# A change to a kernel

A Trainium2 kernel in raw Bass. Each change is traced through the code before it is run; then its result is given, and at the end why.

## The inputs

From the reference program:

~~~python
D_MODEL = 1024
BATCH = 1
SEQ = 1024
DEPTH = 2
DEC_BATCH = 8
DEC_SEQ = 1
PAST_LEN = 2048
PAGE_SIZE = 128
N_A = DEPTH // 2
N_B = DEPTH - N_A
GLA_HEADS = 4
GLA_DK = D_MODEL // 2 // GLA_HEADS
GLA_DV = (3 * D_MODEL // 4) // GLA_HEADS
GLA_QK = GLA_HEADS * GLA_DK
GLA_V = GLA_HEADS * GLA_DV
GLA_RANK = 16
GLA_TAU = 16.0
GLA_CHUNK = 64
HEAD_DIM = 64
DIL_KV_HEADS = 4
DIL_PAIRS = ((128, 1), (512, 4), (2048, 16))
N_GROUPS = len(DIL_PAIRS)
WIN_MAX = max(w for w, _ in DIL_PAIRS)
B_Q = N_GROUPS * DIL_KV_HEADS * HEAD_DIM
B_KV = DIL_KV_HEADS * HEAD_DIM
MEM_TOKENS = 256
MEM_HEADS = 4
MEM_Q = MEM_HEADS * HEAD_DIM
A_SPLITS = [GLA_QK, 2 * GLA_QK, 2 * GLA_QK + GLA_V, 2 * GLA_QK + 2 * GLA_V,
            2 * GLA_QK + 2 * GLA_V + GLA_RANK]
A_IN = 2 * GLA_QK + 2 * GLA_V + GLA_RANK + MEM_Q
A_OUT = GLA_V + MEM_Q
B_IN = B_Q + MEM_Q
B_OUT = B_KV + MEM_Q
D_FF = -(-8 * D_MODEL // (3 * 256)) * 256
ROPE_THETA = 10000.0
EPS = 1e-6
def setup_inputs(seed: int = 0) -> dict:
    key = jax.random.key(seed)
    ks = iter(jax.random.split(key, 32))
    def nrm(shape, scale):
        return jax.random.normal(next(ks), shape, jnp.float32) * scale
    def gain(shape):
        return 1.0 + nrm(shape, 0.05)
    win_rows = min(WIN_MAX, PAST_LEN)
    return {
        "x_prompt": nrm((BATCH, SEQ, D_MODEL), 1.0),
        "x_sample": nrm((DEC_BATCH, DEC_SEQ, D_MODEL), 1.0),
        "state_gla": nrm((N_A, DEC_BATCH, GLA_HEADS, GLA_DK, GLA_DV), 0.5),
        "cache_win_k": nrm((DEC_BATCH, win_rows, DIL_KV_HEADS, HEAD_DIM), 1.0),
        "cache_win_v": nrm((DEC_BATCH, win_rows, DIL_KV_HEADS, HEAD_DIM), 1.0),
        "cache_mem_k": nrm((DEPTH, DEC_BATCH, MEM_TOKENS, MEM_HEADS, HEAD_DIM), 1.0),
        "cache_mem_v": nrm((DEPTH, DEC_BATCH, MEM_TOKENS, MEM_HEADS, HEAD_DIM), 1.0),
        "mem_prompt": nrm((BATCH, MEM_TOKENS, D_MODEL), 1.0),
        "norm1": gain((DEPTH, D_MODEL)),
        "norm2": gain((DEPTH, D_MODEL)),
        "a_w_in": nrm((N_A, D_MODEL, A_IN), D_MODEL ** -0.5),
        "a_w_gate2": nrm((N_A, GLA_RANK, GLA_QK), GLA_RANK ** -0.5),
        "a_b_gate": nrm((N_A, GLA_QK), 0.1),
        "a_g_onorm": gain((N_A, GLA_DV)),
        "a_w_out": nrm((N_A, A_OUT, D_MODEL), A_OUT ** -0.5),
        "kv_norm": gain((D_MODEL,)),
        "w_kv": nrm((D_MODEL, 2 * B_KV), D_MODEL ** -0.5),
        "g_k": gain((HEAD_DIM,)),
        "b_w_in": nrm((N_B, D_MODEL, B_IN), D_MODEL ** -0.5),
        "b_g_q": gain((N_B, HEAD_DIM)),
        "b_w_out": nrm((N_B, B_OUT, D_MODEL), B_OUT ** -0.5),
        "mem_norm": gain((DEPTH, D_MODEL)),
        "w_mem_kv": nrm((DEPTH, D_MODEL, 2 * MEM_Q), D_MODEL ** -0.5),
        "g_mem_q": gain((DEPTH, HEAD_DIM)),
        "g_mem_k": gain((DEPTH, HEAD_DIM)),
        "w_ffn_gu": nrm((DEPTH, D_MODEL, 2 * D_FF), D_MODEL ** -0.5),
        "w_ffn_down": nrm((DEPTH, D_FF, D_MODEL), D_FF ** -0.5),
    }
def setup_inputs(seed=0):
    import zlib
    import numpy as np
    out = dict(_drawn_inputs(seed))
    spreads = {}
    factors = {'b_g_q': 8.0, 'g_mem_q': 8.0}
    for name, (base, spread) in spreads.items():
        noise = np.random.default_rng([zlib.crc32(name.encode()), seed]).standard_normal(out[name].shape)
        drawn = base * np.exp(spread * noise) if base else spread * noise
        out[name] = __import__('jax').numpy.asarray(drawn.astype(out[name].dtype))
    for name, factor in factors.items():
        out[name] = (out[name] * factor).astype(out[name].dtype)
    return out
~~~

## The kernel

This version passes the check below. Parts that the changes do not touch are left out, as marked.

~~~python
from contextlib import ExitStack
import numpy as np
import concourse.bass as bass
from concourse import mybir
F32 = mybir.dt.float32
F32R = mybir.dt.float32r
BF16 = mybir.dt.bfloat16
U8 = mybir.dt.uint8
ACT = mybir.ActivationFunctionType
ALU = mybir.AluOpType
AX = mybir.AxisListType
P = 128
D = 1024
KT = D // P
SEQ, NB = 1024, 8
T = SEQ + NB
CH = T // 3
NCH = 3
MEM = 256
HD = 64
# ... lines 21 to 26 left out
WSLOT = 3
NSTAGE = 5
NWIN = 129
GROUPS = ((P, 1), (512, 4), (2048, 16))
A_M, A_R, A_Q, A_K, A_V, A_G = range(0, 2), (2,), range(3, 7), range(7, 11), range(11, 17), range(17, 23)
NA_IN = 23
B_M, B_K, B_Q, B_V = range(0, 2), range(2, 4), range(4, 10), range(10, 12)
NB_IN = 12
NB_NORM = 30
# ... lines 36 to 45 left out
NG = 68
def chunk(c):
    return slice(c * CH, (c + 1) * CH)
# ... lines 49 to 53 left out
def last_added(order, c):
    return order.index((KT - 1 if c < NCH - 1 else KT - 2, c))
# ... lines 56 to 70 left out
def turned_pieces(rows, g, c):
    lo, n = c * CH, min(CH, SEQ - c * CH)
    out = []
    if g == 1:
        for nb in range(2):
            a, b = max(lo, 512 * nb), min(lo + n, 512 * nb + 512)
            if a < b:
                into = rows[:, 512 * nb:512 * nb + 512].rearrange("p (r m) -> p r m", r=4)[:, :, (a - 512 * nb) // 4:(b - 512 * nb) // 4]
                out.append((into, lambda v, a=a, b=b: v[:, a - lo:b - lo].rearrange("p (m r) -> p r m", r=4)))
    else:
        into = rows[:, 0:SEQ].rearrange("p (c m) -> p c m", c=8)[:, :, lo // 8:(lo + n) // 8]
        out.append((into, lambda v: v[:, 0:n].rearrange("p (m c) -> p c m", c=8)))
    if n < CH:
        out.append((rows[:, SEQ:T], lambda v: v[:, n:CH]))
    return out
def key_blocks(g, blk):
    before = {0: blk - 1 if blk >= 1 else None, 1: blk - 4 if blk >= 4 else None, 2: None}[g]
# ... lines 88 to 94 left out
def trunk_program(nc, x_d, mem_d, w_d, cst_d, lvl_d, tri_d, gain_d, gate2_d, rope_d, state_d,
# ... lines 96 to 98 left out
    with ctx:
# ... lines 100 to 105 left out
        ROW = T * 4
# ... lines 107 to 115 left out
        O_C = O_H + KT * ROW
        cst = at("cst", [P, NCST], O_C)
        ident, ones, head_ones = cst[:, 0:128], cst[:, 128:256], cst[:, 256:384]
        swap = cst[:, 384:512]
        smp_col = cst[:, 512:520]
        smp_head = cst[:, 520:776].rearrange("p (t m) -> p t m", t=2)
        gain = at("gain", [P, NG], O_C + 4128)
# ... lines 123 to 125 left out
        turn_in = at("turn_in", [P, 2, CH], O_C + 15360)
        zero = at("zero", [P, 1], O_C + 18112)
        O_L = O_C + 18144
# ... lines 129 to 166 left out
        rope = at("rope", [P, 2, T], O_L + 8 * ROW)
# ... lines 168 to 217 left out
        banks = [bank(i) for i in range(8)]
# ... lines 219 to 229 left out
        s_xt, s_hi, s_lo = sem("normed"), sem("hi_made"), sem("split")
        s_mm = sem("products")
        s_ev = sem("evacuated")
# ... lines 233 to 252 left out
        s_rope, s_rsw, s_rc, s_rs_ = (sem("rope_" + n) for n in ("landed", "swapped", "cos", "sin_and_sum"))
# ... lines 254 to 268 left out
        NORM_A1, NORM_A2, NORM_KV, NORM_B2 = (1 + 3 * i for i in range(4))
# ... lines 270 to 283 left out
        STEPS_A, STEPS_B, STEPS_AO = steps_of(NA_IN), steps_of(NB_IN), tiles_by_chunk(5)
# ... lines 285 to 296 left out
        def place_b(t, c):
            if (t, c) in STAGED:
                return stage[:, STAGED.index((t, c)) % NSTAGE]
            return dest_b(t)[0][:, chunk(c)]
        HEAD_B = [(place_b(t, c), dest_b(t)[1], c) for t, c in STEPS_B[:NB_NORM]]
        ROPE_B = [i for i, (t, c) in enumerate(STEPS_B[:NB_NORM]) if t not in B_M]
        ROPE_STAGED = [ROPE_B.index(STEPS_B.index(tc)) for tc in STAGED]
        HN_B = 10
        def rope_done(i):
            return HN_B + ROPE_B[i] + 1
        def ropes_before(n):
            return sum(1 for i in ROPE_B if i < n)
# ... lines 309 to 317 left out
        EV_KV = 8 + 3 * NA_IN
        EV_END = EV_KV + 3 * NB_IN
# ... lines 320 to 323 left out
        def own_columns(turned):
            return bass.AP(turned.tensor, turned.offset, [[512, P], [40, 4], [4, 2], [1, 4]])
# ... lines 326 to 340 left out
        def norm_half(n, half):
            return 2 * n + half
# ... lines 343 to 349 left out
        def _(sp):
# ... lines 351 to 372 left out
            def gates_in(hh):
                half = slice(HD * (hh % 2), HD * (hh % 2) + HD)
                rows = g_rows[hh // 3]
                sp.dma_start(rows[:, 0], g_spill[:, hh]).then_inc(s_gland, 16)
                sp.dma_start(rows[half, 1], g_spill[half, 4 + hh // 2]).then_inc(s_gland, 16)
# ... lines 378 to 417 left out
        def _(pool):
# ... lines 419 to 452 left out
            def widened(wide, rows):
                for m in range(2):
                    v = wide[:]
                    nc.gpsimd.tensor_copy(bass.AP(v.tensor, v.offset + P * m + m, [[2 * P * H, P], [2 * P, H], [32, 4]]),
                                          rows[:, :, SEQ + 4 * m:SEQ + 4 * m + 4]).then_inc(s_prep, 1)
# ... lines 458 to 486 left out
            def scaled(t):
# ... lines 488 to 490 left out
                rows = w_raw[:, u % WSLOT].rearrange("p (k m) -> p k m", k=KT)
                nc.gpsimd.tensor_tensor(rows, rows, gain[:, g0:g0 + KT].unsqueeze(2).broadcast_to([P, KT, P]), ALU.mult).then_inc(s_wg, 1)
# ... lines 493 to 517 left out
        def _(pe):
# ... lines 519 to 533 left out
            def norm_sum(n, nk, width):
                pe.wait_ge(s_fold, n)
                if norm_before(n) is not None:
                    pe.wait_ge(s_xt, norm_half(norm_before(n), 1))
                if n in (NORM_A2 + 2, NORM_B2 + 2):
                    pe.wait_ge(s_tsq, 24 if n < NORM_B2 else 48)
                for k in range(nk):
                    src = sq[:, k, 0:width] if n < NORM_A2 or NORM_KV <= n < NORM_B2 else sq[:, ((n - 1) % NCH, SQ_LAST)[k], 0:width]
# ... lines 542 to 548 left out
            def mem_tile(t):
# ... lines 550 to 556 left out
                if t >= 6:
                    pe.wait_ge(s_ev, t - 5)
# ... lines 559 to 571 left out
            def mem_attention(L, mq, n):
                if n in MEM_AT[L]:
                    i = MEM_AT[L].index(n)
# ... lines 575 to 585 left out
                if n - 2 in MEM_AT[L]:
                    a = NBLK * L + MEM_AT[L].index(n - 2)
# ... lines 588 to 592 left out
                if n - 4 in MEM_AT[L]:
                    i = MEM_AT[L].index(n - 4)
# ... lines 595 to 605 left out
            def step_product(u0, ev0, norm, n, t, c, between=None):
# ... lines 607 to 609 left out
                if n < 9:
                    pe.wait_ge(s_lo, norm_half(norm + c, 0))
                    middle = s_lo, norm_half(norm + c, 1)
                pe.wait_ge(s_ev, ev0 + max(n - 2, 0))
# ... lines 614 to 627 left out
            for n, (t, c) in enumerate(STEPS_A):
# ... lines 629 to 632 left out
                if n in MEM_TURN:
                    i = MEM_TURN.index(n)
# ... lines 635 to 640 left out
                if 0 <= i < 6:
                    pe.wait_ge(s_ev, 8 + 3 * (A_V[i] + 1))
# ... lines 643 to 686 left out
            def level_scores(hh, l):
# ... lines 688 to 692 left out
                if n == 1:
                    pe.wait_ge(s_ev, 8 + 3 * NA_IN)
# ... lines 695 to 730 left out
            def outs_turned(hh, half):
                rows = slice(HD * (hh % 2), HD * (hh % 2) + HD)
# ... lines 733 to 736 left out
                for b in range(4):
                    mm = pe.matmul(banks[5 + 2 * half][rows, b * P:(b + 1) * P], o_tok[:, 4 * half + b, P:DV], ident, start=True, stop=True)
# ... lines 739 to 752 left out
            def sample_updates(r):
# ... lines 754 to 758 left out
                for m in range(2):
                    for j in range(4):
                        rows = slice(32 * j, 32 * j + 32)
                        bk = banks[j if r == H - 1 else 4 + j]
                        mm = pe.matmul(bk[:, m * DV:(m + 1) * DV], k_one[rows, r, m], v_one[rows, r * DV:(r + 1) * DV], start=True, stop=True)
# ... lines 764 to 773 left out
            pe.wait_ge(s_ev, 8 + 3 * NA_IN - 1)
# ... lines 775 to 840 left out
            def swiglu(L, norm, u0, next_norm):
                def step(j, first=False, last=False):
                    def at_(base, k):
                        return base if first else k * j + base
                    def gate_up(q, c):
# ... lines 846 to 849 left out
                        if first and q < 2:
                            if 3 * q + c < 5:
                                pe.wait_ge(s_res, 24 * L + (21, 22, 23, 20, 24)[3 * q + c])
                            pe.wait_ge(s_lo, norm_half(norm + c, 0))
                            middle = s_lo, norm_half(norm + c, 1)
# ... lines 855 to 877 left out
                                mm.then_inc(s_mm, 1)
                            else:
                                mm.then_inc(s_wused, 2)
                            if late and n == KT + 4:
                                norm_sum(next_norm, 2, CH)
                    if first:
                        for c in range(NCH):
                            gate_up(0, c)
                            gate_up(1, c)
                            if c == 0:
                                norm_sum(norm + 2, 2, CH)
                        steps = [(q, c) for q in range(2, 4) for c in range(NCH)]
                    else:
                        steps = [(q, c) for q in range(4) for c in range(NCH)]
                    late = last and next_norm is not None
                    for q, c in steps[:-1] if late else steps:
                        gate_up(q, c)
                    pe.wait_ge(s_wlo, at_(u0 + 6, 6))
                    down(0, late)
                    if late:
                        pe.wait_ge(s_down, at_(24 * JFF * L + 6, 24))
                        gate_up(3, NCH - 1)
                    down(1, late)
                    down(2, late)
                step(0, first=True)
                with pe.Fori(1, JFF - 1) as j:
                    step(j)
                step(JFF - 1, last=True)
            swiglu(0, NORM_A2, U_FFA, NORM_KV)
            for n, (t, c) in enumerate(STEPS_B):
                if n < 3:
                    pe.wait_ge(s_down, 24 * JFF - 5 + n)
                if n - 3 in ROPE_B:
                    pe.wait_ge(s_rc, ropes_before(n - 2))
                step_product(U_KV, EV_KV, NORM_KV, n, t, c)
                if n == 0:
                    pe.wait_ge(s_down, 24 * JFF - 2)
                    norm_sum(NORM_KV + 1, HK, CH)
                if n == 2:
# ... lines 917 to 928 stand in the diff
                    mem_samples(1, SMP_PE.index(n))
            pe.wait_ge(s_ev, EV_END)
            pe.wait_ge(s_tri, 1)
            pe.wait_ge(s_hn, rope_done(-1))
            pe.wait_ge(s_ptk, 4 * NBLK)
            def keys_of(g, par, pair, blk):
                return tokens_of(k_b[par, pair], 0, blk) if g == 0 else kp[par, g - 1, pair, blk * P:(blk + 1) * P]
            def maxima_scores(i, pair, g):
                if g > 0:
                    pe.wait_ge(s_kp, 2 * g)
                per = 4 if g == 2 else 2
                for b in range(NBLK // per):
                    if g == 2:
                        masks = [(0, tri[:, 4:5].broadcast_to([P, 4, P]))]
                        pairs = [(4 * b + m, 4 * b + m) for m in range(4)]
                    else:
                        pairs, masks = [], []
                        for m, blk in enumerate(range(2 * b, 2 * b + 2)):
                            kbs = [kb for kb, _ in key_blocks(g, blk)]
                            pairs += [(blk, kb) for kb in (kbs if len(kbs) == 2 else kbs * 2)]
                            masks.append((2 * m, tri[:, 1:3] if len(kbs) == 2 else tri[:, 2:3].broadcast_to([P, 2, P])))
                    for x in range(2):
                        if i + x >= 4:
                            pe.wait_ge(s_m1, i + x - 3)
                        for m, mask in masks:
                            pe.matmul(banks[(i + x) % 4][:, m * P:m * P + mask.shape[1] * P], tri[:, 0], mask, start=(m == 0), stop=False,
                                      skip_group_check=True)
                    for m, (blk, kb) in enumerate(pairs):
                        for x in range(2):
                            mm = pe.matmul(banks[(i + x) % 4][:, m * P:(m + 1) * P], q_b[halves_of[x], 2 * g + pair, blk * P:(blk + 1) * P],
                                           keys_of(g, halves_of[x], pair, kb), start=False, stop=(m == 3), skip_group_check=True)
                            if m == 3:
                                mm.then_inc(s_w1, 1)
                    i += 2
                return i
            def window_samples(part):
                if part == 0:
                    pe.wait_ge(s_wqb, 13)
                    pe.wait_ge(s_wkn, 3)
# ... lines 968 to 1105 left out
        def _(act):
            act.dma_start(mt[:, HK:KT], mem_d[:, HK:KT]).then_inc(s_mem[1], 16)
            act.dma_start(cst[:], cst_d).then_inc(s_cst, 16)
            act.dma_start(gain[:], gain_d).then_inc(s_gain, 16)
            nc.scalar.preload_act_table_set("natural_log_exp_and_others")
            def rstd_of(bank_, out, scale, log_sem, exp_sem, n):
                nc.scalar.activation(out, bank_, ACT.Ln, scale=scale, bias=EPS).then_inc(log_sem, 1)
                act.wait_ge(log_sem, n + 1)
                nc.scalar.activation(out, out, ACT.Exp, scale=-0.5).then_inc(exp_sem, 1)
# ... lines 1115 to 1122 left out
            def unit_hi(u):
# ... lines 1124 to 1126 left out
                nc.scalar.activation(w_hi[:, u % WSLOT], w_raw[:, u % WSLOT], ACT.Copy).then_inc(s_whi, 1)
# ... lines 1128 to 1130 left out
            def norm_hi_half(n, dst, half):
                act.wait_ge(s_xt, norm_half(n, half))
                k = slice(HK * half, HK * (half + 1))
                nc.scalar.activation(dst[:, k], xt[:, k], ACT.Copy).then_inc(s_hi, 1)
# ... lines 1135 to 1150 left out
            for half in range(2):
                act.wait_ge(s_mx0, half + 1)
                k = slice(HK * half, HK * (half + 1))
                nc.scalar.activation(x_hi[:, k, T - 2 * MEM:T - MEM], mem_xt[:, 0, k], ACT.Copy).then_inc(s_mh0, 1)
            unit_hi(2)
            chunk_square(0, 0)
            for t in range(8):
# ... lines 1158 to 1160 left out
                nc.scalar.activation(dst, banks[t % 6][:, 0:MEM], ACT.Copy).then_inc(s_ev, 1)
                unit_hi(t + WSLOT)
                if t == 0:
                    chunk_square(0, 1)
                    act.wait_ge(s_xt, 1)
                    nc.scalar.activation(x_hi[:, :, T - MEM:T], mem_xt[:, 1], ACT.Copy).then_inc(s_hi, 1)
# ... lines 1167 to 1174 left out
            act.wait_ge(s_ev, 8)
            act.dma_start(mv_d, mv_raw[:]).then_inc(s_out, 16)
            def mem_attention(L, n):
                if n in MEM_AT[L]:
                    a = NBLK * L + MEM_AT[L].index(n)
                    act.wait_ge(s_nb, a + 1)
                    for par in range(2):
                        for r in range(2):
                            j = 2 * par + r
                            head = banks[3 + par][:, r * MEM:(r + 1) * MEM]
                            op = nc.scalar.activation(head, head, ACT.Exp,
                                                      scale=HD ** -0.5, bias=nbias[:, j:j + 1], accum_out=psums[:, j:j + 1])
                    op.then_inc(s_pe, 1)
                if n - 2 in MEM_AT[L]:
                    a = NBLK * L + MEM_AT[L].index(n - 2)
# ... lines 1190 to 1192 left out
                    for b in range(2):
                        op = nc.scalar.activation(mem_pt[L][:, 4 * b:4 * b + 4], banks[3 + b][:].rearrange("p (j m) -> p j m", j=4), ACT.Copy)
                        op.then_inc(s_ptk, 1)
            def mem_samples(L, part):
                bk, dp, dst4, p_blk = mem_bk, dps[L], dst4s[L], p_blks[L]
                if part == 0:
                    act.wait_ge(s_dnb, 2 * L + 2)
                    nc.scalar.activation(dp[:], bk, ACT.Exp, scale=HD ** -0.5, bias=dst4[:, 1:2], accum_out=dst4[:, 2:3]).then_inc(s_dpe, 1)
                if part == 1:
                    act.wait_ge(s_dpt, L + 1)
                    for kt in range(2):
                        nc.scalar.activation(own_blocks(p_blk[:, kt], 2 * NB * 32), own_columns(bk[:, kt * P:(kt + 1) * P]), ACT.Copy).then_inc(s_dptk, 1)
            def gates(hh, part):
                z, temp = gate_bufs[hh]
                for c in range(NCH if part == 0 else 0):
# ... lines 1208 to 1215 left out
                    nc.scalar.activation(z[:, chunk(c)], banks[(3 if hh == 0 else 4) + c][:, 0:CH], ACT.Identity,
                                         bias=gain[:, G_BIAS + hh:G_BIAS + hh + 1]).then_inc(s_zb, 1)
                if part == 1 and hh >= 2:
                    act.wait_ge(s_la, hh)
                if part == 1:
# ... lines 1221 to 1223 left out
                    nc.scalar.activation(temp, temp, ACT.Exp, scale=-1.0).then_inc(s_zt, 1)
# ... lines 1225 to 1227 left out
            def sample_decay(hh):
                act.wait_ge(s_la, hh + 1)
                nc.scalar.activation(a_smp[:, hh], gate_bufs[hh][0][:, SEQ:T], ACT.Exp, scale=1.0 / TAU).then_inc(s_as, 1)
            for n, (t, c) in enumerate(STEPS_A):
                rows, scale = P, 1.0
                if t in A_Q:
                    dst, scale = q_a[:, t - A_Q[0], chunk(c)], float(P) ** -0.5
# ... lines 1235 to 1243 left out
                elif t in A_R:
                    dst, rows = glr[:, chunk(c)], 16
# ... lines 1246 to 1252 left out
                nc.scalar.activation(dst, banks[n % 3][0:rows, 0:CH], ACT.Silu if t in A_G else ACT.Copy, scale=scale).then_inc(s_ev, 1)
                if n < len(HEAD_A):
                    if HN_MK + n >= 4:
                        act.wait_ge(s_ev, 8 + n + 1)
# ... lines 1257 to 1277 left out
                if n == 3 * NA_IN - 3:
                    act.wait_ge(s_df, 1)
                    nc.scalar.activation(dec0[:], dec0[:], ACT.Exp, scale=1.0 / TAU).then_inc(s_ex, 1)
                if t in A_G and c == NCH - 1:
                    act.wait_ge(s_ev, 8 + 3 * (t + 1))
# ... lines 1283 to 1285 left out
            act.wait_ge(s_ev, 8 + 3 * NA_IN)
            nc.scalar.preload_act_table_set("natural_log_exp_and_others")
            def keys_kept(hh):
# ... lines 1289 to 1292 left out
                for b in range(2):
                    nc.scalar.activation(k_tok[:, 4 * b:4 * b + 4], banks[2 * (n % 2) + b][:].rearrange("p (j m) -> p j m", j=4), ACT.Copy).then_inc(s_kt, 1)
            def outs_normed(hh, half):
# ... lines 1296 to 1306 left out
                nc.scalar.activation(rs, ss, ACT.Ln, scale=1.0 / DV, bias=EPS).then_inc(s_orm, 1)
                act.wait_ge(s_orm, k + 2)
                nc.scalar.activation(rs, rs, ACT.Exp, scale=-0.5).then_inc(s_orm, 1)
                act.wait_ge(s_orm, k + 3)
                for b in range(4):
                    op = nc.scalar.activation(o_toks[hh // 3][:, 4 * half + b], out(b), ACT.Copy, scale=rs[:, b:b + 1])
                op.then_inc(s_osc, 1)
            def sample_kept(r):
# ... lines 1315 to 1318 left out
                nc.scalar.activation(o_st[:, 1, r:r + 1], o_st[:, 0, r:r + 1], ACT.Ln, scale=1.0 / DV, bias=EPS).then_inc(s_sst, 1)
                act.wait_ge(s_sst, 4 * r + 2)
                nc.scalar.activation(o_st[:, 1, r:r + 1], o_st[:, 1, r:r + 1], ACT.Exp, scale=-0.5).then_inc(s_sst, 1)
                act.wait_ge(s_sst, 4 * r + 3)
                nc.scalar.activation(v_one[:, r * DV:(r + 1) * DV], out, ACT.Copy, scale=o_st[:, 1, r:r + 1]).then_inc(s_sst, 1)
            def decays(hh, l):
                n = NSTEP * hh + l
                if l < NLEV:
                    act.wait_ge(s_df, NLEV * hh + l + 1)
                    nc.scalar.activation(dec[:, n % 3], dec[:, n % 3], ACT.Exp, scale=1.0 / TAU).then_inc(s_ex, 1)
# ... lines 1329 to 1332 left out
                if l == NLEV:
                    nc.scalar.activation(dec[:, n % 3], b_cum[:], ACT.Exp, scale=1.0 / TAU).then_inc(s_ex, 1)
                    if hh >= 1:
                        act.wait_ge(s_ex, NSTEP * hh)
                    nc.scalar.activation(b_sum[:], b_cum[:, P - 1::P], ACT.Copy, scale=1.0 / TAU).then_inc(s_bs, 1)
                    return
                act.wait_ge(s_bs, hh + 1)
                for b in range(NBLK):
                    cols = slice(b * P, (b + 1) * P)
                    op = nc.scalar.activation(dec[:, n % 3, cols], b_cum[:, cols], ACT.Exp, scale=-1.0 / TAU, bias=b_sum[:, b:b + 1])
                op.then_inc(s_ex, 1)
            def between_decays(hh, l):
                if hh == 0:
# ... lines 1346 to 1351 left out
                    if l == 1:
                        act.wait_ge(s_sx, SX_VALUES)
                        nc.scalar.activation(v_one[:, 0:512], banks[4][:], ACT.Copy).then_inc(s_sxk, 1)
                        nc.scalar.activation(v_one[:, 512:768], banks[5][:, 0:256], ACT.Copy).then_inc(s_sxk, 1)
                    if l in (3, 4):
                        mem_samples(0, l - 3)
                    if l == 5:
                        act.wait_ge(s_sx, SX_KEYS)
                        for i in range(2):
                            nc.scalar.activation(k_one[:, 2 * i:2 * i + 2].rearrange("p h m d -> p (h m d)"), banks[4 + i][:], ACT.Copy).then_inc(s_sxk, 1)
# ... lines 1362 to 1366 left out
                if l == 4:
                    if hh >= 1:
                        act.wait_ge(s_st, NBLK * hh)
                    nc.scalar.activation(b_end[:], b_cums[hh % 2][:, P - 1::P], ACT.Exp, scale=1.0 / TAU).then_inc(s_be, 1)
# ... lines 1371 to 1384 left out
            def mix_hi(rows, cols, src):
                return nc.scalar.activation(x_hi[:, rows, cols], src, ACT.Copy)
# ... lines 1387 to 1431 left out
            def swiglu(L, u0, mm0, late):
                def step(j, first=False, last=False):
                    def at_(base, k):
                        return base if first else k * j + base
                    for f in range(2):
                        for c in range(NCH):
                            if c < NCH - 1:
                                act.wait_ge(s_mm, at_(mm0 + (2 * c + 1 if first and f == 0 else 4 * f + c + 1), MM_FF))
                            else:
                                act.wait_ge(s_wused, at_(u0 + 2 * f + 1, 6))
                            done = 6 * JFF * L + 3 * f + c - 2
                            if done > 0 or not first:
                                act.wait_ge(s_hid, at_(done, 6))
                            nc.scalar.activation(sil[:, c], banks[c][:, 0:CH], ACT.Silu).then_inc(s_sil, 1)
                        if last and f == 1:
                            nc.scalar.preload_act_table_set("natural_log_exp_and_others")
                        for c in range(NCH):
                            if last and f == 1 and c == NCH - 1:
                                norm_square(0)
                            act.wait_ge(s_hid, at_(6 * JFF * L + 3 * f + c + 1, 6))
                            nc.scalar.activation(hid_hi[:, f, chunk(c)], hid[:, c], ACT.Copy).then_inc(s_hhi, 1)
                step(0, first=True)
                with act.Fori(1, JFF - 1 if late else JFF) as j:
                    step(j)
                if late:
                    step(JFF - 1, last=True)
            def norm_square(c, halves_=range(2)):
                for half in halves_:
                    act.wait_ge(s_down, 24 * (JFF - 1) + KT * c + HK * (half + 1))
                    act.wait_ge(s_sum, NORM_KV + c)
                    k = slice(HK * half, HK * (half + 1))
                    nc.scalar.activation(sq[:, k], h[:, k, chunk(c)], ACT.Square).then_inc(s_sq, 1)
            swiglu(0, U_FFA, MM_FFA, True)
            norm_rstd(NORM_KV, CH)
            norm_square(1, [0])
            norm_hi_half(NORM_KV, x_hi[:, :, chunk(0)], 0)
            norm_hi_half(NORM_KV, x_hi[:, :, chunk(0)], 1)
            norm_square(1, [1])
            def kept(n):
                t, c = STEPS_B[n]
                tile_ready(act, MM_KV, U_KV, t, c)
# ... lines 1473 to 1480 stand in the diff
                    if n < NB_NORM:
                        act.wait_ge(s_ev, EV_KV + n + 1)
                        head_square(HN_B + n, HEAD_B[n][0])
            kept(0)
            norm_rstd(NORM_KV + 1, CH)
            norm_square(2)
            norm_hi(NORM_KV + 1, x_hi[:, :, chunk(1)])
            act.dma_start(rope[:], rope_d).then_inc(s_rope, 16)
            for n in range(3 * NB_IN):
                if n >= 1:
                    kept(n)
                if n == 2:
                    norm_rstd(NORM_KV + 2, CH)
                if 1 <= n <= NB_NORM:
                    head_rstd(HN_B + n - 1, CH)
                if n == 2:
                    norm_hi(NORM_KV + 2, x_hi[:, :, chunk(2)])
                if n == 2:
                    act.dma_start(h_spill, h[:]).then_inc(s_hsp, 16)
                if n == 6:
                    act.wait_ge(s_hsp, 16)
                    act.dma_start(cks[1][:], cmk_d[1]).then_inc(s_cache, 16)
                    act.dma_start(cvs[1][0][:], cmv_d[1, :, 0]).then_inc(s_cache, 16)
                mem_attention(1, n)
                if n == CV_AT:
                    act.wait_ge(s_dsc, 2)
                    act.dma_start(cvs[1][1][:], cmv_d[1, :, 1]).then_inc(s_cache, 16)
                if n in SMP_ACT:
                    mem_samples(1, SMP_ACT.index(n))
                if n == NB_NORM + 2:
                    act.wait_ge(s_hn, HN_B + NB_NORM)
                    act.dma_start(tri_raw[:], tri_d).then_inc(s_tri_in, 16)
                    act.wait_ge(s_hn, rope_done(-1))
                    act.dma_start(kwin_d, k_b[:]).then_inc(s_out, 16)
            act.wait_ge(s_wused, U_KV + NB_IN)
            act.wait_ge(s_ev, EV_END)
            act.dma_start(vwin_d, v_b[:]).then_inc(s_out, 16)
            act.wait_ge(s_dpo, 3)
# ... lines 1519 to 1522 left out
            nc.scalar.activation(pd[:], banks[6][:, 0:3 * NWIN].rearrange("p (g m) -> p g m", g=3), ACT.Exp, scale=HD ** -0.5,
# ... lines 1524 to 1526 left out
            for g in range(3):
                nc.scalar.activation(own_blocks(pw_blk[:, g], 3 * NB * 32), own_columns(banks[7][:, g * P:(g + 1) * P]), ACT.Copy).then_inc(s_dptk_, 1)
            for i in range(12):
                g, b = i // 4, i % 4
                act.wait_ge(s_v3t, i + 1)
                nc.scalar.activation(v3[:, g, 2 * b:2 * b + 2].rearrange("p n (t x e) -> p (n t) x e", t=2, e=HD)[:, :, 0::2],
                                     banks[4 + i % 2][:].rearrange("p (n x e) -> p n x e", n=4, e=HD), ACT.Copy).then_inc(s_v3, 1)
            def sums_copied(pair, b):
# ... lines 1535 to 1539 left out
                for x in range(2):
                    nc.scalar.activation(o_rl[halves_of[x], 512 * b:512 * b + 512], banks[4 + 2 * x + b][halves_of[1 - x]], ACT.Copy).then_inc(s_wl, 1)
            for i in range(2 * NW):
# ... lines 1543 to 1547 left out
                for x in range(2):
                    nc.scalar.activation(pw[:, i % 2, x, 0:n], banks[2 * (i % 2) + x][:, 0:n * P].rearrange("p (n m) -> p n m", n=n), ACT.Exp,
                                         scale=HD ** -0.5).then_inc(s_we, 1)
# ... lines 1551 to 1558 left out
            nc.scalar.activation(mix_hi0[:, 0:2], tok_b[:, :, chunk(0)], ACT.Copy).then_inc(s_chi, 1)
            nc.scalar.activation(mix_hi0[:, 2:3], mq_b[:, 0:1, chunk(0)], ACT.Copy)
            nc.scalar.activation(mix_hi3[:], mq_b[:, 1:2, chunk(0)], ACT.Copy).then_inc(s_chi, 1)
            for c in (1, 2):
                nc.scalar.activation(x_hi[:, 2:4, chunk(c)], mq_b[:, :, chunk(c)], ACT.Copy).then_inc(s_chi, 1)
            sums_copied(1, 1)
            for c in (1, 2):
                act.wait_ge(s_wod, 3 + c)
                nc.scalar.activation(x_hi[:, 0:2, chunk(c)], tok_b[:, :, chunk(c)], ACT.Copy).then_inc(s_chi, 1)
            residual_squares(1, STEPS_BO, NORM_B2, {14: [("rstd", 0)], 17: [("hi", 0)], 22: [("rstd", 1), ("hi", 1)], 23: [("rstd", 2), ("hi", 2)]})
            swiglu(1, U_FFB, MM_FFB, False)
            for c in range(NCH):
                for rows in ((slice(0, KT),) if c < NCH - 1 else (slice(0, 5), slice(5, 7), slice(7, KT))):
                    act.wait_ge(s_down, 48 * JFF - KT * (NCH - 1 - c) - (KT - rows.stop))
                    act.dma_start(y_d[:, rows, chunk(c)], h[:, rows, chunk(c)]).then_inc(s_out, 16)
            act.wait_ge(s_out, 16 * 9)
        @block.vector
        def _(dve):
# ... lines 1577 to 1585 left out
            def norm_apply(n, src, g0, dst, done=s_xt):
                w = src.shape[2]
                dve.wait_ge(s_rs, n + 1)
                for k in range(KT):
                    op = nc.vector.scalar_tensor_tensor(out=dst[:, k], in0=src[:, k], scalar=gain[:, g0 + k:g0 + k + 1],
                                                        in1=norm_bank(n, w), op0=ALU.mult, op1=ALU.mult)
# ... lines 1592 to 1594 left out
            def norm_lo(n, dst, hi, src):
                for half in range(2 if n else 1):
                    k = slice(HK * half, HK * (half + 1)) if n else slice(0, KT)
                    dve.wait_ge(s_hi, norm_half(n, half) if n else 1)
                    nc.vector.tensor_tensor(dst[:, k], src[:, k], hi[:, k].bitcast(F32), ALU.subtract).then_inc(s_lo, 1)
            def apply_chunk(n, c, g0):
                if n >= 1:
                    dve.wait_ge(s_lo, norm_half(n - 1, 1))
# ... lines 1603 to 1605 left out
            def head_apply(i, src, g, dst):
                dve.wait_ge(s_hrs, i + 1)
                nc.vector.scalar_tensor_tensor(out=dst, in0=src, scalar=gain[:, g:g + 1], in1=banks[6][:, 0:src.shape[1]],
                                               op0=ALU.mult, op1=ALU.mult).then_inc(s_hn, 1)
# ... lines 1610 to 1625 left out
            def mem_attention(L, mq, n):
                if n in MEM_AT[L]:
                    a = NBLK * L + MEM_AT[L].index(n)
# ... lines 1629 to 1636 left out
                    nc.vector.tensor_scalar(nbias, nmax, HD ** -0.5, None, ALU.mult).then_inc(s_nb, 1)
                if n - 1 in MEM_AT[L]:
                    a = NBLK * L + MEM_AT[L].index(n - 1)
# ... lines 1640 to 1646 left out
                    for par in range(2):
                        pair = slice(2 * par, 2 * par + 2)
                        op = nc.vector.tensor_tensor(mem_pr[L][:, pair], banks[3 + par][:].rearrange("p (r m) -> p r m", r=2),
                                                     rsums[:, pair].unsqueeze(2).broadcast_to([P, 2, MEM]), ALU.mult)
                    op.then_inc(s_pn, 1)
                if n - 4 in MEM_AT[L]:
                    i = MEM_AT[L].index(n - 4)
# ... lines 1654 to 1659 left out
            def cumulate(hh, blocks=range(NBLK)):
                z = gate_bufs[hh][0]
                dve.wait_ge(s_la, hh + 1)
                for b in blocks:
                    cols = slice(b * P, (b + 1) * P)
                    nc.vector.tensor_tensor_scan(b_cums[hh % 2][:, cols], ones, z[:, cols], 0.0, ALU.mult, ALU.add).then_inc(s_bc, 1)
            for n in range(3 * NA_IN):
# ... lines 1667 to 1679 left out
                if n in MEM_TURN:
                    i = MEM_TURN.index(n)
# ... lines 1682 to 1694 left out
            def mem_samples(L, mq, part):
# ... lines 1696 to 1705 left out
                if part == 1:
# ... lines 1707 to 1709 left out
                    nc.vector.tensor_scalar(dst4[:, 1:2], dst4[:, 0:1], HD ** -0.5, None, ALU.mult).then_inc(s_dnb, 1)
                if part == 2:
# ... lines 1712 to 1714 left out
                    nc.vector.tensor_scalar(dp[:], dp[:], dst4[:, 3:4], None, ALU.mult).then_inc(s_dpn, 1)
                if part == 3:
                    dve.wait_ge(s_dpo, 2 * L + 1)
                    nc.vector.tensor_tensor(dp[:], bk, smp_head.rearrange("p t m -> p (t m)"), ALU.mult).then_inc(s_dpn, 1)
# ... lines 1719 to 1721 left out
            def decayed(hh, l):
                n = NSTEP * hh + l
                dve.wait_ge(s_ex, n + 1)
                if l == NLEV:
                    dve.wait_ge(*((s_go, 2 * hh) if hh >= 1 else (s_dpo, 1)))
                    nc.vector.tensor_tensor(q_dec[:], q_a[:, hh, 0:SEQ], dec[:, n % 3], ALU.mult).then_inc(s_mu, 1)
# ... lines 1728 to 1730 left out
                if l == NLEV + 1:
                    nc.vector.tensor_tensor(dqk[:, n % 2], k_a[:, hh, 0:SEQ], dec[:, n % 3], ALU.mult).then_inc(s_mu, 1)
# ... lines 1733 to 1736 left out
                nc.vector.tensor_tensor(xlo, halves(k_a[:, hh, 0:SEQ], s)[0], elo, ALU.mult)
                nc.vector.tensor_tensor(xhi, halves(q_a[:, hh, 0:SEQ], s)[1], ehi, ALU.mult).then_inc(s_mu, 1)
            def keep(hh, l):
# ... lines 1740 to 1748 left out
                if l < NLEV:
                    s = 2 ** l
                    for b in range(2):
                        into = s_accs[hh % 2][:, 4 * b:4 * b + 4].rearrange("p b (n h s) -> p b n h s", h=2, s=s)[:, :, :, 1]
                        mask = halves(lvl[:, l], s)[1].unsqueeze(1).broadcast_to(list(into.shape))
                        scores = banks[2 * (n % 2) + b][:].rearrange("p (b n h s) -> p b n h s", b=4, h=2, s=s)[:, :, :, 1]
                        op = nc.vector.copy_predicated(into, mask, scores)
# ... lines 1756 to 1761 left out
            def states(hh, half):
                for b in range(4 * half, 4 * half + 4):
# ... lines 1764 to 1773 left out
                    else:
                        dve.wait_ge(s_st, NBLK * hh + b)
                        nc.vector.scalar_tensor_tensor(out=st[:, b], in0=st[:, b - 1], scalar=b_end[:, b:b + 1], in1=up,
                                                       op0=ALU.mult, op1=ALU.add).then_inc(s_st, 1)
            def sample_states(r):
# ... lines 1779 to 1781 left out
                for b in range(NB):
                    bk = banks[b % 4 if r == H - 1 else 4 + b % 4]
                    nc.vector.scalar_tensor_tensor(out=st_ring[r % 2][:, b], in0=st_ring[r % 2][:, b], scalar=a_smp[:, r, b:b + 1],
                                                   in1=bk[:, (b // 4) * DV:(b // 4 + 1) * DV], op0=ALU.mult, op1=ALU.add).then_inc(s_sn, 1)
            def outs_gated(hh, half):
                rows = slice(HD * (hh % 2), HD * (hh % 2) + HD)
# ... lines 1788 to 1791 left out
                nc.vector.scalar_tensor_tensor(out=o_a[:, hh, cols], in0=banks[4 + 2 * half][:], scalar=gain[:, G_ON:G_ON + 1],
                                               in1=g[:, 0, cols], op0=ALU.mult, op1=ALU.mult)
                nc.vector.scalar_tensor_tensor(out=o_a[rows, 4 + hh // 2, cols], in0=banks[5 + 2 * half][rows], scalar=gain[rows, G_ON + 1:G_ON + 2],
                                               in1=g[rows, 1, cols], op0=ALU.mult, op1=ALU.mult).then_inc(s_y, 1)
            dve.wait_ge(s_ev, 8 + 3 * (A_K[-1] + 1))
# ... lines 1797 to 1831 left out
            def mix_lo(rows, cols, src):
                return nc.vector.tensor_tensor(x_lo[:, rows, cols], src, x_hi[:, rows, cols].bitcast(F32), ALU.subtract)
# ... lines 1834 to 1837 left out
            for c in range(NCH):
# ... lines 1839 to 1843 left out
                if c == 1:
                    dve.wait_ge(s_sx, SX_OUTS)
                    dve.wait_ge(s_gsmp, 16)
                    for rows, bk, g0 in ((slice(0, 4), banks[1], G_ON), (slice(4, 6), banks[2], G_ON + 1)):
                        n = rows.stop - rows.start
                        for j in range(4):
                            op = nc.vector.scalar_tensor_tensor(out=o_a[:, rows, SEQ + j:T:4],
                                                                in0=bk[:, 0:n * P].rearrange("p (n m) -> p n m", n=n)[:, :, 32 * j:32 * j + 2],
                                                                scalar=gain[:, g0:g0 + 1], in1=g_smp[:, rows, j::4], op0=ALU.mult, op1=ALU.mult)
# ... lines 1853 to 1858 left out
            def add_residual(L, order, mm0, u0, per_unit, norm, g0, between):
                n_added = added_before(order, 3 * KT)
                mm = 0
                def square_added(m):
# ... lines 1863 to 1867 left out
                    if t > 1:
                        dve.wait_ge(s_tacc, n_added * L + added_before(order, order.index((t - 1, c)) + 1))
# ... lines 1870 to 1890 left out
            def swiglu(L, u0, mm0, last_norm):
                def step(j, first=False, last=False):
                    def at_(base, k):
                        return base if first else k * j + base
                    def hidden(f, c):
# ... lines 1896 to 1903 left out
                        nc.vector.tensor_tensor(hid[:, c], sil[:, c], banks[3 + c][:, 0:CH], ALU.mult).then_inc(s_hid, 1)
# ... lines 1905 to 1940 left out
            def wide_apply(n, c):
                dve.wait_ge(s_lo, norm_half(n - 1, 1))
                dve.wait_ge(s_rs, n + 1)
                for half in range(2):
                    k = slice(HK * half, HK * (half + 1))
                    nc.vector.tensor_tensor(xt[:, k], h[:, k, chunk(c)], norm_bank(n, CH).unsqueeze(1).broadcast_to([P, HK, CH]), ALU.mult).then_inc(s_xt, 1)
            def lo_half(n, c, half):
                k = slice(HK * half, HK * (half + 1))
                dve.wait_ge(s_hi, norm_half(n, half))
                nc.vector.tensor_tensor(x_lo[:, k, chunk(c)], xt[:, k], x_hi[:, k, chunk(c)].bitcast(F32), ALU.subtract).then_inc(s_lo, 1)
            def norm_in_last_step(n):
                if n == KT - 1:
                    fold(SQ_KV, NORM_KV, CH)
                if n == KT + 6:
                    wide_apply(NORM_KV, 0)
                if n == 2 * KT + 3:
                    lo_half(NORM_KV, 0, 0)
                if n == 2 * KT + 5:
                    lo_half(NORM_KV, 0, 1)
            swiglu(0, U_FFA, MM_FFA, norm_in_last_step)
            half_fold(SQ_KV + 1)
            wide_apply(NORM_KV + 1, 1)
            lo_chunk(NORM_KV + 1, 1)
            half_fold(SQ_KV + 2)
            dve.wait_ge(s_rope, 16)
            for n in range(3 * NB_IN):
                if n == 3:
                    wide_apply(NORM_KV + 2, 2)
                    lo_chunk(NORM_KV + 2, 2)
                if n in ROPE_B:
                    x, g, c = HEAD_B[n]
                    i = ROPE_B.index(n)
                    dve.wait_ge(s_hsq, HN_B + n + 1)
                    if i in ROPE_STAGED:
                        j = ROPE_STAGED.index(i)
                        if j == 0:
                            dve.wait_ge(s_hsp, 16)
                        if j >= NSTAGE:
                            dve.wait_ge(s_hn, rope_done(ROPE_STAGED[j - NSTAGE]))
                    nc.vector.scalar_tensor_tensor(out=x, in0=banks[n % 3][:, 0:CH], scalar=gain[:, g:g + 1], in1=rope[:, 0, chunk(c)],
                                                   op0=ALU.mult, op1=ALU.mult).then_inc(s_rc, 1)
                if n - 1 in ROPE_B:
# ... lines 1983 to 1990 stand in the diff
                    dve.wait_ge(s_hrs, HN_B + n)
                    dve.wait_ge(s_rs_, 2 * i + 2)
                    if i in ROPE_STAGED:
                        t = STAGED[ROPE_STAGED.index(i)][0]
                        for into, of in turned_pieces(q_b[:, t - B_Q[0]], (t - B_Q[0]) // 2, c):
                            op = nc.vector.tensor_tensor(into, of(x), of(root), ALU.mult)
                        op.then_inc(s_hn, 1)
                    else:
                        nc.vector.tensor_tensor(x, x, root, ALU.mult).then_inc(s_hn, 1)
                elif 1 <= n <= NB_NORM:
                    x, g, c = HEAD_B[n - 1]
                    head_apply(HN_B + n - 1, x, g, x)
                mem_attention(1, mq_b, n)
                if n in SMP_DVE:
                    if n == SMP_DVE[0]:
                        dve.wait_ge(s_hn, HN_B + 8)
                    mem_samples(1, mq_b, SMP_DVE.index(n))
                if n == NB_NORM + 3:
                    dve.wait_ge(s_hn, rope_done(-1))
                    nc.vector.memset(qw_blk[:], 0.0).then_inc(s_wqb, 1)
                    dve.wait_ge(s_wqb, 1)
                    for g in range(3):
                        for t2 in range(2):
                            for par in range(2):
                                v = qw_blk[halves_of[par], g, t2]
                                diag = bass.AP(v.tensor, v.offset + 2 * t2 + par, [[3 * 2 * NB * 32, HD], [36, NB]])
                                nc.vector.tensor_copy(diag, q_b[halves_of[par], 2 * g + t2, SEQ:T]).then_inc(s_wqb, 1)
            dve.wait_ge(s_tri_in, 16)
            nc.vector.tensor_copy(tri[:], tri_raw[:]).then_inc(s_tri, 1)
            dve.wait_ge(s_wused, U_KV + NB_IN)
            def head_row(hh):
                nc.vector.tensor_copy(sel[:, hh], ident[0:H, hh:hh + 1].broadcast_to([H, P])).then_inc(s_sel, 1)
            def maxima(i, pair, g):
                per = 4 if g == 2 else 2
                for b in range(NBLK // per):
                    for hh in (2 * pair, 2 * pair + 1):
                        dve.wait_ge(s_w1, i + 1)
                        nc.vector.tensor_reduce(m_col[:, g, hh, per * b:per * (b + 1)], banks[i % 4][:].rearrange("p (n m) -> p n m", n=per),
# ... lines 2029 to 2031 left out
            def window_samples(part):
                if part == 0:
# ... lines 2034 to 2036 left out
                    nc.vector.tensor_scalar(wst[:, 1:2], wst[:, 0:1], HD ** -0.5, None, ALU.mult).then_inc(s_db, 1)
                if part == 1:
# ... lines 2039 to 2041 left out
                    nc.vector.tensor_scalar(pd[:], pd[:], wst[:, 3:4], None, ALU.mult).then_inc(s_dp, 1)
# ... lines 2043 to 2045 left out
                    nc.vector.tensor_scalar(wst[:, 8:16], smp_col, wst[:, 4:5], None, ALU.mult).then_inc(s_dn, 1)
                if part == 2:
                    dve.wait_ge(s_dnb_, 1)
                    nc.vector.tensor_tensor(v_new[:], banks[6][:, 384:384 + 2 * NB].rearrange("p (t b) -> p t b", t=2), v_b[:, :, SEQ:T],
                                            ALU.mult).then_inc(s_dvn, 1)
                if part == 3:
                    dve.wait_ge(s_do, 1)
                    nc.vector.tensor_tensor(w_own[:], banks[6][:, 0:256], smp_head.rearrange("p t m -> p (t m)"), ALU.mult).then_inc(s_dp, 1)
# ... lines 2054 to 2085 left out
            nc.vector.tensor_scalar(nm_row[:], m_row[:], -1.0, None, ALU.mult).then_inc(s_nm, 1)
# ... lines 2087 to 2093 left out
            def scaled(pair, b):
# ... lines 2095 to 2105 left out
                nc.vector.tensor_tensor(tok_b[:, pair, cols], o_sb[:, cols], o_rl[:, cols], ALU.mult).then_inc(s_wod, 1)
            def last_scaled(part, cols):
                nc.vector.reciprocal(o_rl[:, cols], o_rl[:, cols]).then_inc(s_wor, 1)
                dve.wait_ge(s_wor, 4 + part)
                for x in range(2):
                    op = nc.vector.tensor_tensor(tok_b[halves_of[x], 1, cols], banks[5 + 2 * x][halves_of[x], cols.start - 512:cols.stop - 512],
                                                 o_rl[halves_of[x], cols], ALU.mult)
# ... lines 2113 to 2136 left out
def _constants():
# ... lines 2138 to 2141 left out
    swap = (i[:, None] == (i[None, :] ^ 32)) * 1.0
# ... lines 2143 to 2145 left out
    cst = np.concatenate([ident, np.ones((P, P)), head, swap, smp, smp_head], axis=1).astype(np.float32)
# ... lines 2147 to 2162 left out
    rope = np.stack([np.concatenate([cos] * 4), np.concatenate([-sin, sin] * 2)], 1).astype(np.float32)
    return cst, lvl, tri, rope
# ... lines 2165 to 2176 left out
def kernel(x_prompt, x_sample, state_gla, cache_win_k, cache_win_v, cache_mem_k, cache_mem_v, mem_prompt,
# ... lines 2178 to 2189 left out
    cst, lvl, tri, rope = _constants()
# ... lines 2191 to 2209 left out
    rows = [n_past - dil * np.arange(1, win // dil + 1) for win, dil in GROUPS]
    wk = np.stack([cache_win_k[:, ix] for ix in rows]).reshape(3, NB, P, 2, P).transpose(4, 3, 0, 1, 2)
    wv = np.stack([cache_win_v[:, ix] for ix in rows]).reshape(3, NB, P, 256).transpose(2, 0, 1, 3)
    arrays = dict(x=x, mem=_rows(mem_prompt[0]), w=weights, cst=cst, lvl=lvl, tri=tri, gain=gains, gate2=a_w_gate2[0],
                  rope=rope, state=state_gla[0].transpose(1, 2, 0, 3), cmk=ck, cmv=cv, wink=wk, winv=wv)
# ... lines 2215 to 2229 left out
~~~

## The check

Each version is built for the chip and then run in the instruction-level simulator with its race detector on. The run must end, and the outputs must be finite and agree with the reference within bounds. A version can fail by a data race, a semaphore race, a deadlock, NaN or inf, wrong values, a read of memory that it has not written, or a refusal by the build. The simulator fills memory that was never written with NaN and refuses most reads of bytes that still belong to an earlier tile.

## Change 1, to the kernel above

~~~diff
--- before.py
+++ after.py
@@ -917,12 +917,6 @@
                     norm_sum(NORM_KV + 2, HK, CH)
                 if 1 <= n <= NB_NORM:
                     head_sum(HN_B + n - 1, CH)
-                if n - 1 in ROPE_B:
-                    i = ROPE_B.index(n - 1)
-                    pe.wait_ge(s_ev, EV_KV + n)
-                    if i:
-                        pe.wait_ge(s_rs_, 2 * i)
-                    pe.matmul(banks[7][:, 0:CH], swap, turn_in[:, i % 2], start=True, stop=True).then_inc(s_rsw, 1)
                 mem_attention(1, mq_b, n)
                 if n in SMP_PE:
                     pe.wait_ge(s_hn, rope_done(-1))
@@ -1473,8 +1467,11 @@
                 if n in ROPE_B:
                     i, g = ROPE_B.index(n), HEAD_B[n][1]
                     if i >= 2:
-                        act.wait_ge(s_rsw, i - 1)
-                    nc.scalar.activation(turn_in[:, i % 2], banks[n % 3][:, 0:CH], ACT.Copy, scale=gain[:, g:g + 1]).then_inc(s_ev, 1)
+                        act.wait_ge(s_rs_, 2 * (i - 2) + 1)
+                    for q in range(4):
+                        rows, into = slice(32 * q, 32 * q + 32), slice(32 * (q ^ 1), 32 * (q ^ 1) + 32)
+                        op = nc.scalar.activation(turn_in[into, i % 2], banks[n % 3][rows, 0:CH], ACT.Copy, scale=gain[rows, g:g + 1])
+                    op.then_inc(s_ev, 1)
                     head_square(HN_B + n, banks[n % 3][:, 0:CH])
                 else:
                     nc.scalar.activation(place_b(t, c), banks[n % 3][:, 0:CH], ACT.Copy).then_inc(s_ev, 1)
@@ -1983,8 +1980,8 @@
                     x, g, c = HEAD_B[n - 1]
                     i = ROPE_B.index(n - 1)
                     turned, root = banks[7][:, 0:CH], banks[6][:, 0:CH]
-                    dve.wait_ge(s_rsw, i + 1)
-                    nc.vector.tensor_tensor(turned, turned, rope[:, 1, chunk(c)], ALU.mult).then_inc(s_rs_, 1)
+                    dve.wait_ge(s_ev, EV_KV + n)
+                    nc.vector.tensor_tensor(turned, turn_in[:, i % 2], rope[:, 1, chunk(c)], ALU.mult).then_inc(s_rs_, 1)
                     dve.wait_ge(s_rc, i + 1)
                     dve.wait_ge(s_rs_, 2 * i + 1)
                     nc.vector.tensor_tensor(x, x, turned, ALU.add).then_inc(s_rs_, 1)
~~~

### Trace

1. Inventory, in diff order.
 - PE loop over `STEPS_B`: drops the `swap` product into `banks[7][:, 0:CH]`, its waits on `s_ev >= EV_KV + n` and `s_rs_ >= 2 * i`, and the only printed increment of `s_rsw`.
 - ACT `kept(n)`: the wait becomes `s_rs_ >= 2 * (i - 2) + 1`. One full-height copy into `turn_in[:, i % 2]` becomes four 32-row copies from `rows` to `into`, and the last one increments `s_ev`.
 - DVE at `n - 1 in ROPE_B`: waits for `s_ev >= EV_KV + n`. It reads `turn_in[:, i % 2]` and `rope[:, 1]`, and writes `turned`, which is still bank 7.

2. Is the permutation the same? `swap` is 1 where `i == j ^ 32`, so the old product gave turned[j] = turn_in[j ^ 32]. The new copies give:
 - q=0: 0..31 to 32..63
 - q=1: 32..63 to 0..31
 - q=2: 64..95 to 96..127
 - q=3: 96..127 to 64..95
 All 128 rows are written once. The gain was applied before the swap at the source row, and `scale=gain[rows, g:g + 1]` is also the source row. The sign lives in `rope[:, 1]`, indexed by destination row in both versions. The values agree, without even a matmul rounding.

3. Are the copies legal? Input is fp32 PSUM at partitions 0/32/64/96, 32 rows, and output is SBUF at another multiple of 32. The kernel already moves partitions on ACT in `sums_copied`, where `o_rl[halves_of[x], ...]` takes `banks[...][halves_of[1 - x]]`. The scale starts at the input's partition, the natural pairing. No printed line has a scaled copy whose output partitions differ, so a small doubt stays about the builder.

4. Is the DVE operation legal? It has two SBUF inputs, both starting at partition 0, so there is no quadrant mismatch. `turned` is PSUM, and the Trainium skill's page on PSUM lets VectorE write it with 4-byte dtypes. `turn_in` is declared like `cst` and `gain` with no dtype argument, and is not bitcast anywhere printed, so it reads as fp32. The next add takes `x` from SBUF and `turned` from PSUM: one PSUM input, as before.

5. Does the DVE see all four copies? The wait is `s_ev >= EV_KV + n`, and step n-1 raises `s_ev` to EV_KV + (n-1) + 1 = EV_KV + n. Only the fourth copy increments. The Trainium skill's TensorE page describes ACT as strict FIFO, and the increment fires on the fourth copy's completion; `mem_attention` likewise signals four Exp operations by one `op.then_inc(s_pe, 1)`. For a first rope step with i=0, the wait is exactly for that step's evacuation. Closed.

6. Reuse of `turn_in`. i=0 and i=1 go to slots 0 and 1 with no wait. i=2 writes slot 0 again after `s_rs_ >= 1`, the increment of the multiply that read slot 0 for i=0. i=3 waits for 3, the multiply of i=1 (increments: multiply 0 to 1, add 0 to 2, multiply 1 to 3). A middle i=10 waits for 17, and multiply 8 brings 2*8+1 = 17. The last i follows the same formula. All `s_rs_` increments come from one DVE queue with waits between, so no other increment can meet the threshold early.

7. Reuse of bank 7 without the PE wait `s_rs_ >= 2 * i`. The writer is now DVE. The add of i-1 reads `turned`, and DVE then stands at `dve.wait_ge(s_rs_, 2 * i + 2)` for that index before the root multiply. So that add has finished before multiply i is even issued. Within one i, the add follows `dve.wait_ge(s_rs_, 2 * i + 1)`, which closes the read after write that FIFO alone would not.

8. Another engine in bank 7 at the same time? The bank's old tenants are earlier products and possibly a norm sum; `norm_bank` is left out. If it is bank 7, `norm_sum(NORM_KV + 2)` comes at PE n=2, before the DVE's `wide_apply(NORM_KV + 2, 2)` at n=3, which waits for `s_rs`. `lo_chunk` follows it before the rope branch of n=3, but its body is not printed. If the first rope step is n=2, the multiply into bank 7 stands behind those. `step_order` lines are left out, so the first index is not certain. Later bank 7 users, the window work, stand after `pe.wait_ge(s_hn, rope_done(-1))`, as does `SMP_PE`. `head_sum` and `root` use bank 6, and the printed memory attention copies use banks 3 and 4.

9. What did the removed PE waits also protect? Product n+3 overwrites bank n%3. It needs the evacuation, `pe.wait_ge(s_ev, ev0 + max(n - 2, 0))`, which is counted on the last of four copies. It needs the square and the DVE cosine read too: `pe.wait_ge(s_rc, ropes_before(n - 2))` covers the cosine operation, which itself waited for `s_hsq >= HN_B + n + 1`. These remain. `head_sum` stood before the removed block at its own n; its waits are not printed. The non-rope heads use it too, so its bank 6 ordering is not expected to come from `s_rs_`. The dropped product never raised `s_mm` or `s_wused`, so no count moves.

10. Could the new ACT wait close a cycle? For consecutive rope steps, kept(n) with index i waits for multiply i-2, made at DVE iteration n-1. Before it, DVE needs `s_hsq >= HN_B + n` (kept(n-1)), `s_ev >= EV_KV + n - 1` (kept(n-2)) and, in iteration n-2, `s_hrs >= HN_B + n - 2` (`head_rstd` at ACT iteration n-2). All precede kept(n) on ACT. Staged destinations also need `s_hsp`, whose DMA is issued at ACT n=2, and earlier `s_hn` values made by DVE itself. Norm chunk 2 on DVE at n=3 needs `norm_rstd` and `norm_hi` at ACT n=2. PE needs, among other things, evacuations of n-3 and the cosine count. No loop forms.

11. Is any waiter on `s_rsw` left? Both printed ones, ACT `i - 1` and DVE `i + 1`, are replaced. Only the declaration remains in the printed lines, which is harmless.

12. Weighing. No printed line yields a fault. The riskiest access is the DVE write of bank 7, now without PE's before it. It is closed against its own readers by `dve.wait_ge(s_rs_, 2 * i + 2)`, and against the window's PE by `s_hn >= rope_done(-1)`. The reuse of `turn_in` is closed by the `2 * (i - 2) + 1` wait. What remains is the unseen `norm_bank` and the shifted scaled copy. The forecast is a pass.

Verdict before the run: it passes the check (chance of passing: 88 in 100).

### Result

The version passed the check. It also gave the right result on a Trainium2 chip.

## Why change 1 passed

A near version deadlocked:

~~~text
DeadlockException: Deadlock detected!
simulate(): machine quiescent with 22 timeline(s) still parked — deadlock:
  core 0 I-11093: parked on SemWait { wait: SyncWait { sync_type: semaphore, id: 192, ant_name: Some("rope_sin_and_sum"), wait_mode: sem_ge_imm, wait_value: Some(6), wait_reg: None }, receive_overhead_ns: 8 }
  core 0 I-13254: parked on SemWait { wait: SyncWait { sync_type: semaphore, id: 127, ant_name: Some("head_squares"), wait_mode: sem_ge_imm, wait_value: Some(20), wait_reg: None }, receive_overhead_ns: 7 }
[cut]
~~~

From that version to this one:

~~~diff
--- before.py
+++ after.py
@@ -1467,11 +1467,9 @@
                 if n in ROPE_B:
                     i, g = ROPE_B.index(n), HEAD_B[n][1]
-                    if i == 0:
-                        act.wait_ge(s_xt, norm_half(NORM_KV, 1))
-                    if i:
-                        act.wait_ge(s_rs_, 2 * i)
+                    if i >= 2:
+                        act.wait_ge(s_rs_, 2 * (i - 2) + 1)
                     for q in range(4):
                         rows, into = slice(32 * q, 32 * q + 32), slice(32 * (q ^ 1), 32 * (q ^ 1) + 32)
-                        op = nc.scalar.activation(banks[7][into, 0:CH], banks[n % 3][rows, 0:CH], ACT.Copy, scale=gain[rows, g:g + 1])
+                        op = nc.scalar.activation(turn_in[into, i % 2], banks[n % 3][rows, 0:CH], ACT.Copy, scale=gain[rows, g:g + 1])
                     op.then_inc(s_ev, 1)
                     head_square(HN_B + n, banks[n % 3][:, 0:CH])
@@ -1984,5 +1982,5 @@
                     turned, root = banks[7][:, 0:CH], banks[6][:, 0:CH]
                     dve.wait_ge(s_ev, EV_KV + n)
-                    nc.vector.tensor_tensor(turned, turned, rope[:, 1, chunk(c)], ALU.mult).then_inc(s_rs_, 1)
+                    nc.vector.tensor_tensor(turned, turn_in[:, i % 2], rope[:, 1, chunk(c)], ALU.mult).then_inc(s_rs_, 1)
                     dve.wait_ge(s_rc, i + 1)
                     dve.wait_ge(s_rs_, 2 * i + 1)
~~~

The fragile place is the wait before `kept(n)` on ACT refills `turn_in[:, i % 2]`. In DVE iteration n, the wait `s_hsq >= HN_B + n + 1` and the cosine product come before the multiply and add for step n-1. ACT runs `head_square(HN_B + n, ...)` only after the copies. So ACT must not wait in `kept(n)` for rope work that DVE does in iteration n.

The near version waited for `s_rs_ >= 2 * i`, the add of rope index i-1. Its message shows "rope_sin_and_sum" parked at 6, so i is 3, and "head_squares" parked at 20 = 10 + 9 + 1, so n is 9. Likely I-11093 is the ACT wait and I-13254 the DVE wait; the message names no engines. The add of index 2 stands behind the square of step 9, and that square stands behind the add.

Here the wait is `2 * (i - 2) + 1`. For i = 3 that is 3, the multiply of index 1. In general it is multiply i-2. Where rope steps i-2 to i are consecutive, that multiply is in DVE iteration n-1, which needs squares only up to `kept(n-1)`; where they are further apart, it comes earlier still. Two `turn_in` slots allow this lag, and the same wait orders the slot's reader before its next writer. Bank 7 now has DVE as its rope writer, and `dve.wait_ge(s_rs_, 2 * i + 2)` orders the add before the next multiply. This rule comes from the code and the message.

The trace in hindsight. The forecast was right. Step 10 decided it: it set the new ACT wait against `s_hsq >= HN_B + n` and found nothing later on ACT than `kept(n-1)` in front of the needed multiply. Step 6 recounts correctly: i=2, 3 and 10 wait for 1, 3 and 17.

Step 8 is false where it says "`step_order` lines are left out"; the printed name is `steps_of`. Step 8 also rested on the unprinted `norm_bank` and on a guessed first rope index, and step 9 on the unprinted waits of `head_sum`.

The pass settles that the build takes the scaled copy across partitions, step 3's doubt, and the chip run gave the right result with it. It shows no race on bank 7 in the simulator, though the unprinted lines stay unread.

To carry over. When a producer's copy replaces another engine's product, check for its new reuse wait whether the awaited work stands, in the consumer's own order, behind a signal the producer raises only after that wait. A second buffer slot helps only if the wait is moved back by one use as well.
